# A change to a kernel

A Trainium2 kernel in raw Bass. Each change is traced through the code before it is run; then its result is given, and at the end why.

## The inputs

From the reference program:

~~~python
D_MODEL = 1024
BATCH = 1
SEQ = 512
DEPTH = 2
DEC_BATCH = 8
DEC_SEQ = 1
PAST_LEN = 2048
PAGE_SIZE = 128
N_MIXERS = 2
N_NSA_LAYERS = (DEPTH + 1) // 2
N_GLA_LAYERS = DEPTH // 2
NSA_HEADS = 16
NSA_HEAD_DIM = D_MODEL // NSA_HEADS
NSA_KV_HEADS = 4
NSA_GROUP = NSA_HEADS // NSA_KV_HEADS
NSA_Q_COLS = NSA_HEADS * NSA_HEAD_DIM
NSA_KV_COLS = 2 * NSA_KV_HEADS * NSA_HEAD_DIM
NSA_GATE_OFF = NSA_Q_COLS + 3 * NSA_KV_COLS
NSA_PROJ = NSA_GATE_OFF + 3 * NSA_HEADS
CMP_BLK = 64
SEL_BLK = 64
N_SEL = 16
WINDOW = 512
WIN_Q_BLK = 128
SEL_Q_BLK = 32
ATTN_SCALE = NSA_HEAD_DIM ** -0.5
ROPE_THETA = 10000.0
NEG_INF = -1e30
SEL_FORCE = 1e4
GLA_HEADS = 4
GLA_DK = D_MODEL // 2
GLA_DV = D_MODEL
GLA_DK_HEAD = GLA_DK // GLA_HEADS
GLA_DV_HEAD = GLA_DV // GLA_HEADS
GLA_RANK = 16
GLA_TAU = 16.0
GLA_CHUNK = 32
GLA_SCALE = GLA_DK_HEAD ** -0.5
GLA_PROJ = 2 * GLA_DK + 2 * GLA_DV + GLA_RANK
D_FF = -(-8 * D_MODEL // (3 * 256)) * 256
DN_ALPHA = (2.0 * DEPTH) ** 0.25
~~~

The reference program's inputs, by name, type and shape:

~~~text
x_prompt: float32 [1, 512, 1024]
x_sample: float32 [8, 1, 1024]
cache_cmp_kv: float32 [1, 160, 128, 2, 4, 64]
cache_slc_kv: float32 [1, 160, 128, 2, 4, 64]
cache_win_kv: float32 [1, 8, 512, 2, 4, 64]
state_gla: float32 [1, 8, 4, 128, 256]
page_table: int32 [8, 16]
nsa_w_in: float32 [1, 1024, 2608]
nsa_b_gate: float32 [1, 48]
nsa_pe_cmp: float32 [1, 64, 2, 64]
nsa_w_cmp1: float32 [1, 64, 2, 64, 64]
nsa_w_cmp2: float32 [1, 2, 64, 64]
nsa_w_out: float32 [1, 1024, 1024]
gla_w_in: float32 [1, 1024, 3088]
gla_w_gate2: float32 [1, 16, 512]
gla_b_gate2: float32 [1, 512]
gla_norm_g: float32 [1, 1024]
gla_w_out: float32 [1, 1024, 1024]
ffn_w_gu: float32 [2, 1024, 5632]
ffn_w_down: float32 [2, 2816, 1024]
ln_g: float32 [2, 2, 1024]
ln_b: float32 [2, 2, 1024]
~~~

## The kernel

This version passes the check below. Parts that the changes do not touch are left out, as marked.

~~~python
from collections import namedtuple
from contextlib import ExitStack
import numpy as np
import concourse.bass as bass
from concourse import mybir
ALU = mybir.AluOpType
ACT = mybir.ActivationFunctionType
AX = mybir.AxisListType
F32 = mybir.dt.float32
F32R = mybir.dt.float32r
I32 = mybir.dt.int32
BF16 = mybir.dt.bfloat16
U32 = mybir.dt.uint32
P = 128
D_MODEL = 1024
KT = D_MODEL // P
SEQ = 512
TILES = SEQ // P
NB = 8
NTOK = SEQ + NB
# ... lines 21 to 24 left out
PAGES = PAST // PAGE
N_POOL = 160
HEADS = 16
G = 4
R = 4
D = 64
BLK = 64
WIN = 512
# ... lines 33 to 42 left out
GH = 4
CH = 32
# ... lines 45 to 52 left out
class Chain:
    def __init__(self, eng, sem):
        self.eng, self.sem, self.n = eng, sem, 0
# ... lines 56 to 59 left out
class Semaphores:
    def __init__(self, nc):
        self.nc, self.all = nc, []
    def new(self, name):
        self.all.append(self.nc.alloc_semaphore(name))
# ... lines 65 to 77 left out
def phase_project(nc, io, ps, xT, X, S, cst):
    RAWS, SLOTS = RAW, 3
# ... lines 80 to 89 left out
    with ExitStack() as ctx:
        def sb(name, shape, dt=F32):
            return ctx.enter_context(nc.sbuf_tensor(name, shape, dt))
        def sem(name):
            return cst["sems"].new(name)
        raw = cst["raw"]
        high, low = sb("pw_high", [P, SLOTS, KT, P], F32R), sb("pw_low", [P, SLOTS, KT, P], F32R)
# ... lines 97 to 108 left out
        w_in = [sem("pw_in%d" % s) for s in range(RAWS)]
# ... lines 110 to 149 left out
        def _(sp):
# ... lines 151 to 153 left out
            for u in range(NU):
                if u >= RAWS:
                    sp.wait_ge(low_done, u - RAWS + 1)
                if u < QT:
                    j, r = u // R, u % R
                    for a in range(2):
                        sp.dma_start(raw[:, u % RAWS, :, 64 * a:64 * a + 64], Wq[:, :, j, a, r, :])\
                            .then_inc(w_in[u % RAWS], 16)
                else:
                    sp.dma_start(raw[:, u % RAWS], W[:, :, column(u):column(u) + P]).then_inc(w_in[u % RAWS], 16)
# ... lines 164 to 172 left out
            sp.dma_start(raw[:, NU % RAWS, :, 0:48], W[:, :, 2560:2608]).then_inc(w_in[NU % RAWS], 16)
# ... lines 174 to 189 left out
        def _(pool):
# ... lines 191 to 194 left out
            def take_low(u):
                pool.wait_ge(high_done, u + 1)
                nc.gpsimd.tensor_tensor(low[:, u % SLOTS], raw[:, u % RAWS], high[:, u % SLOTS].bitcast(F32),
                                        ALU.subtract).then_inc(low_done, 1)
            def x_low(n):
# ... lines 200 to 202 left out
                nc.gpsimd.tensor_tensor(X[1][part], xT[part], X[0][part].bitcast(F32), ALU.subtract).then_inc(xl_done, 1)
# ... lines 204 to 223 left out
        def _(pe):
# ... lines 225 to 279 left out
            pe.wait_ge(w_in[NU % RAWS], arrived(NU))
# ... lines 281 to 288 left out
        def _(act):
            def round_high(u):
                if u >= SLOTS:
                    act.wait_ge(proj_done, u - SLOTS + 1)
                act.wait_ge(w_in[u % RAWS], arrived(u))
                nc.scalar.copy(high[:, u % SLOTS], raw[:, u % RAWS]).then_inc(high_done, 1)
# ... lines 295 to 298 left out
            for n in range(2 * NT):
# ... lines 300 to 304 left out
                nc.scalar.copy(X[0][part], xT[part]).then_inc(xh_done, 1)
            for u in range(1, SLOTS):
                round_high(u)
            for u in range(NU):
# ... lines 309 to 316 left out
                nc.scalar.copy(halves(target(u)), ps[:, 2 * (u % 2):2 * (u % 2) + 2, 0:HALF]).then_inc(raw_done, 1)
# ... lines 318 to 329 left out
        def _(dve):
# ... lines 331 to 363 left out
            for a in range(2):
                own = slice(64 * a, 64 * a + 64)
# ... lines 366 to 376 left out
def phase_compress(nc, io, ps, S, cst):
# ... lines 378 to 382 left out
    NALL = NB * PAGES * G + XC
# ... lines 384 to 391 left out
    with ExitStack() as ctx:
        def sb(name, shape, dt=F32):
            return ctx.enter_context(nc.sbuf_tensor(name, shape, dt))
# ... lines 395 to 402 left out
        MAXC = COLS + XC
        other, pre, sig = (nc.alloc_sbuf_tensor_at("c_" + n, [P, 2, MAXC], F32,
                                                   offset=cst["raw_at"] + 8 * NALL + 8 * MAXC * i)
                           for i, n in enumerate(("other", "pre", "sig")))
        rows_sp, rows_act, rows_sw = ([sem("rows_%s%d" % (n, s)) for s in range(2)] for n in ("sp", "act", "sw"))
# ... lines 408 to 462 left out
        def _(act):
# ... lines 464 to 467 left out
            for n, (c, p) in enumerate(UN):
                own = slice(64 * c, 64 * c + 64)
                k = COLS + extra(n)
                if n == len(UN) - 1:
                    act.wait_ge(cst["cmp_out"], 16 * 4)
                    for g in range(G):
                        act.wait_ge(sT_done, g // 2 + 1)
                        nc.scalar.copy(sT[:, g], ps[:, 4 + g, :]).then_inc(sT_ready, 1)
# ... lines 476 to 482 left out
                nc.scalar.activation(sig[own, :, 0:k], pre[own, :, 0:k], ACT.Sigmoid).then_inc(sig_done, 1)
                read_ahead(act, n + 3, 1)
        @block.vector
        def _(dve):
# ... lines 487 to 501 left out
            def prompt_softmax():
# ... lines 503 to 511 left out
                nc.vector.tensor_tensor(sp_[:], sp_[:], mx[:].unsqueeze(2).to_broadcast([P, NP4, NPB]),
                                        ALU.subtract).then_inc(e_ready, 1)
# ... lines 514 to 524 left out
            for n, (c, p) in enumerate(UN):
# ... lines 526 to 529 left out
                own, far = slice(64 * c, 64 * c + 64), slice(64 - 64 * c, 128 - 64 * c)
# ... lines 531 to 540 left out
                if p == 0:
                    nc.vector.tensor_copy(other[own, 0, COLS:COLS + 1], bank[far, 0, COLS:COLS + 1]).then_inc(bias_done, 1)
# ... lines 543 to 545 left out
                nc.vector.tensor_copy(other[own, :, 0:k], bank[far, :, 0:k]).then_inc(other_done, 1)
# ... lines 547 to 550 left out
                nc.vector.scalar_tensor_tensor(out=pre[own, :, 0:k], in0=bank[own, :, 0:k], scalar=pe_bias[own],
                                               in1=other[own, :, 0:k], op0=ALU.add, op1=ALU.add).then_inc(pre_done, 1)
# ... lines 553 to 556 left out
                nc.vector.tensor_tensor(hid[own, :, p * COLS:(p + 1) * COLS], pre[own, :, 0:COLS],
                                        sig[own, :, 0:COLS], ALU.mult).then_inc(hid_done, 1)
# ... lines 559 to 626 left out
    kind, q, s = step
# ... lines 628 to 631 left out
        at = [(q * QB + b) * PAGES + s * SUBP + m for b in batches for m in range(SUBP)]
# ... lines 633 to 652 left out
def phase_cmp_attention(nc, io, ps, S, cst):
    NPB = SEQ // BLK
    COLS = NB * PAGES * G
    with ExitStack() as ctx:
        def sb(name, shape, dt=F32):
            return ctx.enter_context(nc.sbuf_tensor(name, shape, dt))
# ... lines 659 to 731 left out
        def _(act):
            act.wait_ge(pT_done, 1)
            nc.scalar.copy(pT[:], ps[:, 3, :].rearrange("p (t q) -> p t q", t=TILES))
            nc.scalar.copy(vn[:], ps[:, 7, :].rearrange("p (c q) -> p c q", c=4)).then_inc(pT_ready, 1)
# ... lines 736 to 776 left out
def phase_attention(nc, io, ps, X, S, cst, next_units):
# ... lines 778 to 793 left out
    def width(n):
        return (UN[n][1] + 1) * P
# ... lines 796 to 823 left out
    ORDER = []
# ... lines 825 to 835 left out
    dealt, ORDER, held, pair_open = ORDER, [], [], False
# ... lines 837 to 857 left out
    for at, x in enumerate(ORDER):
# ... lines 859 to 861 left out
        kind, n, f = step
# ... lines 863 to 867 left out
    with ExitStack() as ctx:
        def sb(name, shape, dt=F32):
            return ctx.enter_context(nc.sbuf_tensor(name, shape, dt))
# ... lines 871 to 893 left out
        at = S["qT_at"] + NPG * P * 4
# ... lines 895 to 910 left out
        def own(a):
# ... lines 912 to 1122 left out
        def _(act):
# ... lines 1124 to 1133 left out
            def out_high(n):
                p, t, _ = UN[n]
                act.wait_ge(o_done, n // 2 + 1)
                nc.scalar.copy(X[0][:, p, t * P:(t + 1) * P], o_raw[:, n // 2 % 2]).then_inc(o_high, 1)
# ... lines 1138 to 1155 left out
        def _(dve):
# ... lines 1157 to 1164 left out
            def gate(n):
# ... lines 1166 to 1252 left out
            for step in ORDER:
# ... lines 1254 to 1258 left out
                if kind == "qk" and 2 <= n < U + 2:
                    gate(n - 2)
# ... lines 1261 to 1272 left out
Unit = namedtuple("Unit", "W col k0 kc src what m first last dst")
Final = namedtuple("Final", "y gain shift sums mean var std")
FOLD = 256
# ... lines 1276 to 1282 stand in the diff
def gate_up_units(W, h0, nh):
    return [Unit(W, (h0 + m + up * FT) * P, 0, KT, "x", ("gate", "up")[up], m, True, True, None)
            for m in range(nh) for up in range(2)]
# ... lines 1286 to 1292 stand in the diff
            self.units += units
            self.first.append(at)
            n = len(units)
# ... lines 1296 to 1302 stand in the diff
        self.end = {p: i for i, p in enumerate(self.passes)}
        kinds = [self.units[u].what for u, _ in self.passes]
        self.kind = kinds
        self.gates = [kinds[:i].count("gate") for i in range(self.n + 1)]
        self.others = [i - g for i, g in enumerate(self.gates)]
        self.ups = [kinds[:i].count("up") for i in range(self.n + 1)]
    def cast_at(self, i):
        if i < 0:
            return range(min(RING, len(self.units)))
        u, hf = self.passes[i]
        return [u + RING] if hf == 1 and u + RING < len(self.units) else []
    def hidden_at(self, u, k, hf):
        stage = max(s for s, at in enumerate(self.first) if at <= u)
        return self.ups[self.end[(self.first[stage - 1] + 2 * k + 1, hf)]] + 1
    def norm_at(self, i, after):
        return [n for n, (_, _, e) in enumerate(self.norms) if min(e + after, self.n - 1) == i]
def folded_product(nc, bank, high, low, parts, k, n, at=None):
    at = k if at is None else at
    nc.tensor.matmul(bank[:, 0:2 * FOLD].rearrange("p (a n) -> p a n", a=2), high, parts[2][:, :, at, 0:FOLD],
                     start=(k == 0), stop=False)
    return nc.tensor.matmul(bank[:, FOLD:2 * FOLD], low, parts[0][:, at, 0:FOLD], start=False, stop=(k == n - 1))
def paired(t):
    return isinstance(t.W, tuple)
def load_unit(sp, raw, w_in, u, t):
    if paired(t):
        for a in range(2):
            for j in range(2):
                sp.dma_start(raw[64 * a:64 * a + 64, u % RAW, R * j:R * j + R],
                             t.W[a][:, j, :, t.col:t.col + P]).then_inc(w_in[u % RAW], 16)
# ... lines 1332 to 1338 stand in the diff
        NNORM -= 2
        before_last, first_half = norms[NNORM - 1][2], norms[NNORM][2]
        norms = norms[:NNORM]
# ... lines 1342 to 1354 stand in the diff
        sg, h = sb("silu", [P, 4, NTOK - FOLD]), sb("h", [P, 4, NTOK - FOLD])
        whole = sb("whole", [P, 2, FOLD])
        high_done, low_done, mm_done = sem("w_high"), sem("w_low"), sem("mm")
        silu_done, out_done, hh_done, hl_done = sem("silu"), sem("out"), sem("h_high"), sem("h_low")
        dve_own, gate_sum = sem("dve_own"), sem("gate_sum")
# ... lines 1360 to 1363 left out
            sem(n) for n in ("ytr", "y_sum", "y_mean", "y_sq", "y_std", "y_rstd", "y_part", "y_done", "y_tabs", "y_out"))
        block = ctx.enter_context(nc.Block())
        def arrived(u):
# ... lines 1367 to 1376 stand in the diff
            else:
                eng.wait_ge(low_done, u + 1 - cast)
        def last_in(s):
            return max(u for u in range(NU) if (u + TURN) % RING == s)
        def width(hf):
            return SPLIT[hf][1] - SPLIT[hf][0]
        def cols(hf):
            return slice(*SPLIT[hf])
        def norm_at(i, after):
            return [n for n in walk.norm_at(i, after) if n < NNORM]
        def y_bank(t, f):
            return (6, 6, 6, 0, 2)[t] + f
# ... lines 1389 to 1397 stand in the diff
            if i < begun:
                eng.wait_ge(cst["pre_mm"], i + 1)
            else:
                eng.wait_ge(mm_done, i + 1 - begun)
# ... lines 1402 to 1438 left out
        def _(pool):
            def take_low(u):
                k = units[u].kc
                pool.wait_ge(high_done, u + 1 - cast)
                nc.gpsimd.tensor_tensor(low(u)[:, 0:k], raw[:, u % RAW, 0:k], high(u)[:, 0:k].bitcast(F32),
                                        ALU.subtract).then_inc(low_done, 1)
            for i in range(-1, NPASS):
                for n in norm_at(i, 5):
                    c = cols(norms[n][1])
                    for k in range(KT):
                        pool.wait_ge(xh_done, n * KT + k + 1)
                        nc.gpsimd.tensor_tensor(X[1][:, k, c], xT[:, k, c], X[0][:, k, c].bitcast(F32),
                                                ALU.subtract).then_inc(xl_done, 1)
# ... lines 1452 to 1454 left out
            if then is not None:
                for u in range(AHEAD):
                    pool.wait_ge(cst["pre_high"][then[0]], u + 1)
                    nc.gpsimd.tensor_tensor(cst["w_low"][:, u], raw[:, u], cst["w_high"][:, u].bitcast(F32),
                                            ALU.subtract).then_inc(cst["pre_low"][then[0]], 1)
        @block.tensor
        def _(pe):
# ... lines 1462 to 1475 left out
            def turn(t):
                if t == 0:
                    pe.wait_ge(centred, 2 * NNORM)
                    pe.wait_ge(std_done, NNORM)
                    pe.wait_ge(out_done, walk.others[first_half + 1])
                elif t == 2:
                    pe.wait_ge(out_done, walk.others[NPASS])
# ... lines 1483 to 1495 left out
            for i, (u, hf) in enumerate(passes):
# ... lines 1497 to 1504 left out
                if i < begun:
                    continue
                if hf == 0 or (u, 0) in passes[0:begun]:
                    split(pe, u)
                if i >= STAT:
                    j = i - STAT
                    if walk.kind[j] == "gate":
                        pe.wait_ge(silu_done, walk.gates[j + 1])
                    else:
                        pe.wait_ge(out_done, walk.others[j + 1])
                c = cols(hf)
                for k in range(t.kc):
                    at = t.k0 + k if t.src == "x" else k
                    if t.src == "h" and t.m == 0:
                        pe.wait_ge(hl_done, walk.hidden_at(u, k, hf))
                    if i in fresh:
# ... lines 1521 to 1527 stand in the diff
                    ins = nc.tensor.matmul(psum(i), low(u)[:, k, :], a[0][:, at, c], start=False, stop=(k == t.kc - 1))
                ins.then_inc(mm_done, 1)
            for n, (_, _, e) in enumerate(norms):
# ... lines 1531 to 1538 left out
        def _(act):
            def round_high(u):
                k = units[u].kc
                if u >= RING:
                    made(act, walk.end[(u - RING, 1)])
                act.wait_ge(w_in[u % RAW], arrived(u))
                nc.scalar.copy(high(u)[:, 0:k], raw[:, u % RAW, 0:k]).then_inc(high_done, 1)
# ... lines 1546 to 1555 left out
            def hidden_high(i):
                u, hf = passes[i]
                j = walk.ups[i]
                act.wait_ge(out_done, walk.others[i + 1])
                nc.scalar.copy(H[0][:, units[u].m, cols(hf)], h[:, j % 4, 0:width(hf)]).then_inc(hh_done, 1)
# ... lines 1561 to 1581 left out
            for i in range(-1, NPASS):
# ... lines 1583 to 1599 left out
                for n in norm_at(i, 4):
# ... lines 1601 to 1606 left out
                    for k in range(KT + 1):
                        if k < KT:
                            shift_of(n, k)
                        if k:
                            act.wait_ge(normed, n * KT + k)
                            nc.scalar.copy(X[0][:, k - 1, c], xT[:, k - 1, c]).then_inc(xh_done, 1)
            if then is not None:
                for u in range(AHEAD):
                    made(act, walk.end[(last_in(u), 1)])
                    act.wait_ge(cst["w_in"][then[0]][u], 16)
                    nc.scalar.copy(cst["w_high"][:, u], raw[:, u]).then_inc(cst["pre_high"][then[0]], 1)
            if store is not None:
                turned(2)
                turned(3)
                deviation(2)
                turned(4)
                deviation(3)
# ... lines 1624 to 1635 stand in the diff
                nc.vector.tensor_scalar(store.mean[r, t:t + 1], store.sums[r, t, 0:1], store.sums[r, t, 1:2],
                                        -1.0 / D_MODEL, ALU.add, ALU.mult).then_inc(y_mean, 1)
            def normed_by_token(t):
                r = slice(0, rows_of(t))
# ... lines 1640 to 1651 left out
            for i, (u, hf) in enumerate(passes):
                t, w, c = units[u], width(hf), cols(hf)
# ... lines 1654 to 1659 left out
                elif t.what == "up":
                    j = walk.ups[i]
                    up = psum(i)
                    if hf == 0:
                        made(dve, i)
                        up = whole[:, 0]
                        if walk.others[i]:
                            dve.wait_ge(out_done, walk.others[i])
# ... lines 1668 to 1674 left out
                    nc.vector.tensor_tensor(H[1][:, t.m, c], h[:, j % 4, 0:w], H[0][:, t.m, c].bitcast(F32),
                                            ALU.subtract).then_inc(hl_done, 1)
# ... lines 1677 to 1682 left out
                elif t.what == "res":
# ... lines 1684 to 1686 left out
                    if hf == 0:
                        add = whole[:, 1]
                        if walk.others[i]:
                            dve.wait_ge(out_done, walk.others[i])
# ... lines 1691 to 1697 left out
                    if t.last and t.m and (store is None or i <= before_last):
                        dve.wait_ge(out_done, walk.others[i + 1])
# ... lines 1700 to 1705 left out
                for n in norm_at(i, 1):
                    w, c = width(norms[n][1]), cols(norms[n][1])
                    dve.wait_ge(mean_done, n + 1)
                    for q in range(2):
                        x = xT[:, 4 * q:4 * q + 4, c]
                        nc.vector.tensor_tensor(x, x, wide(ps[:, STAT, 0:w], 4), ALU.subtract).then_inc(centred, 1)
# ... lines 1712 to 1737 left out
def phase_gla(nc, io, ps, xT, X, T, cst, r_units, next_units):
    NT = len(ROWS)
    NCH = SEQ // CH
    CPT = P // CH
    SS, EARLY, LOW0, LM = 6, 3, 3072, 32
    SLOTS = CPT + 1
    NR = len(r_units)
    KV = [(t, hp) for t in range(TILES) for hp in range(2)]
# ... lines 1746 to 1748 left out
    ORDER = [("low", 0), ("pass", 0), ("zs", 0)]
# ... lines 1750 to 1754 left out
    for b in range(NB):
# ... lines 1756 to 1761 left out
        if b in (0, 1, 3, 4, 6):
            ORDER.append(("pass", 8 + (0, 1, 3, 4, 6).index(b)))
        if b:
            ORDER.append(("so", b - 1))
    ORDER += [("pass", 13), ("so", NB - 1), ("sfin", 0), ("att", 0), ("att", 1)]
    for t in range(TILES):
        ORDER.append(("kv", 2 * t))
        if t:
            ORDER += [("rec", t - 1), ("norm", t - 1)]
        else:
# ... lines 1772 to 1778 stand in the diff
            ORDER += [("pass", 15), ("silu", 0)]
        if 1 <= t < TILES - 1:
            ORDER.append(("att", t + 1))
        ORDER += [("o", t), ("sq", t)]
# ... lines 1783 to 1789 stand in the diff
    for step in ORDER:
        if step == ("kv", 2):
            banks = (0, 1, 6, 7)
        FILL[step] = n
        for f in range(fills(step)):
            at = banks[n % len(banks)]
            BANK.append((at, used.get(at, 0)))
            used[at] = used.get(at, 0) + 1
            n += 1
    with ExitStack() as ctx:
        def sb(name, shape, dt=F32):
# ... lines 1801 to 1810 stand in the diff
        st = nc.alloc_sbuf_tensor_at("g_state", [P, SLOTS, GH, 256], F32, offset=ep_at)
        lowT = nc.alloc_sbuf_tensor_at("g_lowT", [P, NTOK], F32, offset=ep_at)
        wg = nc.alloc_sbuf_tensor_at("g_w_gate2", [P, 512], F32, offset=ep_at + 2080)
        wl = cst["w_low_rank"]
        ends = sb("ends", [P, GH, NCH])
        ki = lb
        ks = a[:].rearrange("p h n -> p (h n)")[:, 0:GH * SEQ].rearrange("p (h n) -> p h n", h=GH)
        ksn = z[:].rearrange("p h n -> p (h n)")[:, 0:GH * SEQ].rearrange("p (t h n) -> p t h n", t=TILES, h=GH)
        att_at = nc.sbuf_base
        att = sb("att", [P, 2, GH, P])
        HI, LO = slice(0, NB), slice(32, 32 + NB)
        vs = nc.alloc_sbuf_tensor_at("g_vs", [32 + NB, D_MODEL], F32R, offset=att_at)
        pick = nc.alloc_sbuf_tensor_at("g_pick", [32 + NB, NB, P], F32R, offset=ep_at + 4 * 2 * GH * SEQ)
        mask, reset = sb("mask", [P, P], I32), sb("reset", [P, SEQ])
        sst_at = nc.sbuf_base
        early = sb("s_state", [P, EARLY, GH, 256])
        late = nc.alloc_sbuf_tensor_at("g_s_late", [P, SS - EARLY, GH, 256], F32, offset=T["o_at"] + 4096)
# ... lines 1828 to 1831 left out
        raw, w_in = cst["raw"], cst["w_in"]["g"]
        high, low = cst["w_high"], cst["w_low"]
# ... lines 1834 to 1837 left out
        high_done, low_done, mm_done, r_act, r_dve = (sem(n) for n in ("high", "low", "mm", "r_act", "r_dve"))
        fill_done, fill_out = sem("fill"), {i: sem("fill_out%d" % i) for i in (0, 1, 6, 7)}
        soft, logsig, lb_ready, ep_done, ends_done, d_ready, as_done, q_ready, en_done, k_ready, ed_done, ks_ready = (
            sem(n) for n in ("soft", "logsig", "lb", "ep_done", "ends", "d", "as_done", "q_scaled", "en", "k_scaled", "ed",
                             "ks_scaled"))
        spread, decayed, s_done, so_done, so_out = (sem(n) for n in ("spread", "decayed", "s_done", "so", "so_out"))
        kv_done, st_done, att_zero = sem("kv"), sem("st"), sem("att_zero")
# ... lines 1845 to 1847 left out
        ach, vch = sem("achain"), sem("vchain")
        block = ctx.enter_context(nc.Block())
        q, k = T["qk"][:, 0:GH, 0:SEQ], T["qk"][:, GH:2 * GH, 0:SEQ]
# ... lines 1851 to 1856 stand in the diff
            at, n = BANK[FILL[step] + f]
            eng.wait_ge(fill_out[at], n + 1)
        def evicted(eng, i):
# ... lines 1860 to 1863 left out
        def split(eng, u):
            if u < AHEAD:
                eng.wait_ge(cst["pre_low"]["g"], u + 1)
            else:
                eng.wait_ge(low_done, u + 1 - AHEAD)
        def filled(eng, step, f=0):
            eng.wait_ge(fill_done, FILL[step] + f + 1)
        def left(ins, step, f=0):
            ins.then_inc(fill_out[bank(step, f)], 1)
        def width(i):
            lo, hi = G_SPLIT[PASSES[i][1]]
            return hi - lo
# ... lines 1876 to 1880 left out
        def _(sp):
# ... lines 1882 to 1893 left out
            for u in range(RAW + AHEAD, NR):
                split(sp, u - RAW)
                load_unit(sp, raw, w_in, u, r_units[u])
            filled(sp, ("vt", 1 + 2 * TILES))
# ... lines 1898 to 1903 left out
                    sp.wait_ge(s_out[b % SS], 16 * (b // SS + 1))
                    sp.wait_ge(so_done, b + 1)
                    state_in(b + SS)
# ... lines 1907 to 1912 stand in the diff
                sp.wait_ge(s_out[s], 16 * len(range(s, NB, SS)))
            sp.wait_ge(p_out, 16)
        @block.gpsimd
        def _(pool):
            def take_low(u):
                pool.wait_ge(high_done, u + 1 - AHEAD)
                nc.gpsimd.tensor_tensor(low[:, u % AHEAD], raw[:, u % RAW], high[:, u % AHEAD].bitcast(F32),
                                        ALU.subtract).then_inc(low_done, 1)
            nc.gpsimd.memset(wg[:], 0.0).then_inc(wg_zero, 1)
            nc.gpsimd.memset(vs[0:LO.start].bitcast(F32), 0.0).then_inc(vs_zero, 1)
            for step in ORDER:
                kind, n = step
                if kind == "sfin":
                    pool.wait_ge(spread, 2 * NB)
                    nc.gpsimd.memset(att[:], 0.0).then_inc(att_zero, 1)
                if kind == "pass" and n % 2 == 1 and n // 2 + AHEAD < NR:
                    take_low(n // 2 + AHEAD)
                if kind == "qd":
                    filled(pool, ("vt", 1 + 2 * TILES))
                    nc.gpsimd.memset(qd[:], 0.0).then_inc(qd_zero, 1)
                if kind in ("gate", "sgate"):
                    at = cols(n) if kind == "gate" else slice(SEQ, NTOK)
                    pool.wait_ge(*((xh_done, n + 1) if kind == "gate" else (sxh_done, 1)))
                    nc.gpsimd.tensor_tensor(X[1][:, :, at], o[:, :, at], X[0][:, :, at].bitcast(F32),
# ... lines 1937 to 1945 stand in the diff
                at, n = BANK[FILL[step] + f]
                if n:
                    pe.wait_ge(fill_out[at], n)
# ... lines 1949 to 1951 left out
            def project(i):
# ... lines 1953 to 1957 left out
                out = ps[:, i % 2, 0:width(i)]
                for kk in range(KT):
                    nc.tensor.matmul(out, high[:, u % AHEAD, kk, :], X[0][:, kk, c], start=(kk == 0), stop=False)
                    nc.tensor.matmul(out, high[:, u % AHEAD, kk, :], X[1][:, kk, c], start=False, stop=False)
                    ins = nc.tensor.matmul(out, low[:, u % AHEAD, kk, :], X[0][:, kk, c], start=False, stop=(kk == KT - 1))
# ... lines 1963 to 2023 left out
            def update(u):
# ... lines 2025 to 2031 left out
                for c in range(CPT):
# ... lines 2033 to 2040 left out
                    ins.then_inc(kv_done, 1)
# ... lines 2042 to 2057 left out
            def turn_out(t):
                for f in range(2):
                    taken(pe, ("o", t), f)
                    at = fill(("oT", t), f)
# ... lines 2062 to 2070 left out
                ins.then_inc(fill_done, 1)
            def next_pass(u):
                pe.wait_ge(cst["pre_low"]["t1"], u + 1)
                pe.wait_ge(xh_done, 2)
# ... lines 2075 to 2081 stand in the diff
                    project(n)
                elif kind == "next":
                    next_pass(n)
                elif kind == "low":
# ... lines 2086 to 2114 left out
        def _(act):
            ch = Chain(act, ach)
            def round_high(u):
                act.wait_ge(mm_done, 2 * (u - AHEAD) + 2)
                act.wait_ge(w_in[u % RAW], arrived(u))
                nc.scalar.copy(high[:, u % AHEAD], raw[:, u % RAW]).then_inc(high_done, 1)
            for step in ORDER:
                kind, n = step
                if kind == "pass":
                    u, hf = PASSES[n]
                    if n not in BY_DVE:
                        act.wait_ge(mm_done, n + 1)
                        nc.scalar.copy(r[:, u, slice(*G_SPLIT[hf])], ps[:, n % 2, 0:width(n)]).then_inc(r_act, 1)
# ... lines 2128 to 2140 left out
                elif kind == "as":
                    act.wait_ge(logsig, 1)
                    nc.scalar.activation(as_[:], z[:, :, SEQ:NTOK], ACT.Exp, scale=1.0 / GLA_TAU).then_inc(as_done, 1)
                elif kind == "decay":
                    act.wait_ge(lb_ready, 1)
                    nc.scalar.activation(ep[:], lb[:], ACT.Exp, scale=1.0 / GLA_TAU).then_inc(ep_done, 1)
                elif kind == "scale_q":
                    act.wait_ge(d_ready, 1)
                    act.wait_ge(ep_done, 1)
                    nc.scalar.activation(ki[:], lb[:], ACT.Exp, scale=-1.0 / GLA_TAU).then_inc(en_done, 1)
# ... lines 2151 to 2182 left out
                elif kind == "norm":
# ... lines 2184 to 2193 left out
                elif kind == "gate":
                    taken(act, ("oT", n), 0)
                    taken(act, ("oT", n), 1)
                    act.wait_ge(mm_done, len(PASSES))
# ... lines 2198 to 2205 stand in the diff
                    nc.scalar.copy(X[0][:, :, SEQ:NTOK], o[:, :, SEQ:NTOK]).then_inc(sxh_done, 1)
                elif kind == "vs":
                    for c in range(2):
                        taken(act, ("vt", c))
                    act.wait_ge(vs_zero, 1)
                    nc.scalar.copy(vs[HI], v[0:NB, NT - 1, :]).then_inc(vs_done, 1)
        @block.vector
        def _(dve):
            ch = Chain(dve, vch)
            def states(u):
                t, hp = KV[u]
                for c in range(CPT):
                    j = t * CPT + c
                    dve.wait_ge(kv_done, CPT * u + c + 1)
                    if t and hp == 0 and c == 0:
                        filled(dve, ("o", t - 1), 1)
# ... lines 2222 to 2232 left out
            for step in ORDER:
# ... lines 2234 to 2251 left out
                elif kind == "pass" and n in BY_DVE:
                    u, hf = PASSES[n]
                    dve.wait_ge(mm_done, n + 1)
                    nc.vector.tensor_copy(r[:, u, slice(*G_SPLIT[hf])], ps[:, n % 2, 0:width(n)]).then_inc(r_dve, 1)
                elif kind == "logsig":
                    dve.wait_ge(soft, 1)
                    nc.vector.scalar_tensor_tensor(out=z[:], in0=z[:], scalar=0.0, in1=a[:], op0=ALU.min,
                                                   op1=ALU.subtract).then_inc(logsig, 1)
# ... lines 2260 to 2267 left out
                elif kind == "decay":
# ... lines 2269 to 2271 left out
                    nc.vector.tensor_tensor(d4, l4[:, :, :, CH - 1:CH].to_broadcast([P, GH, NCH, CH]), l4,
                                            ALU.subtract).then_inc(d_ready, 1)
# ... lines 2274 to 2294 left out
                elif kind == "qd":
                    dve.wait_ge(qd_zero, 1)
                    diag = qd[:].rearrange("p h b x -> p h (b x)")[:, :, 0:NB * 33 - 32:33]
                    nc.vector.tensor_scalar(diag, T["qk"][:, 0:GH, SEQ:NTOK], GSCALE, None, ALU.mult).then_inc(qd_ready, 1)
# ... lines 2299 to 2335 left out
                elif kind == "gate":
                    dve.wait_ge(silu, 1)
                    for f in range(2):
                        filled(dve, ("oT", n), f)
                        for x in range(4):
                            kk = 4 * f + x
# ... lines 2342 to 2346 left out
def shape_tables():
# ... lines 2348 to 2359 left out
    own = (q // HEADS == k // (PAGES * G)) & ((q % HEADS) // R == k % G)
# ... lines 2361 to 2377 left out
def feed_forward_stages(io, layer):
    gu, down = (io[n][layer].rearrange("(k p) n -> p k n", p=P) for n in ("ffn_w_gu", "ffn_w_down"))
    stages = []
# ... lines 2381 to 2384 left out
def build(nc, io):
    with ExitStack() as top:
        def sb(name, shape, dt=F32):
            return top.enter_context(nc.sbuf_tensor(name, shape, dt))
        ps = top.enter_context(nc.psum_tensor("ps", [P, 8, 512], F32))
        cst = {"ident": sb("ident", [P, P]), "in": top.enter_context(nc.semaphore("consts_in")), "n": 16,
               "window_out": top.enter_context(nc.semaphore("window_out"))}
        cst["ps"] = ps
        for part in ("sp", "sw"):
            cst["pages_" + part] = [top.enter_context(nc.semaphore("pages_%s%d" % (part, i))) for i in range(DEPTH)]
# ... lines 2395 to 2407 left out
        with nc.Block() as block, nc.sbuf_tensor("vec_rows", [VECS, P], F32) as rows, \
                nc.semaphore("vec_in") as vec_in, nc.semaphore("vec_tr") as vec_tr:
# ... lines 2410 to 2428 left out
        cst["raw"] = sb("w_raw", [P, RAW, KT, P])
        cst["raw_at"] = nc.sbuf_base - RAW * KT * P * 4
        cst["w_in"] = {n: [top.enter_context(nc.semaphore("w_in%d_%s" % (i, n))) for i in range(RAW)] for n in ("t0", "g", "t1")}
        cst["pre_high"], cst["pre_low"] = ({n: top.enter_context(nc.semaphore("pre_%s_%s" % (part, n))) for n in ("g", "t1")}
# ... lines 2433 to 2438 left out
        X = [x_parts[:, part] for part in range(2)] + [x_parts]
# ... lines 2440 to 2488 left out
        cst["w_high"], cst["w_low"] = (sb("w_%s_ahead" % n, [P, AHEAD, KT, P], F32R) for n in ("high", "low"))
# ... lines 2490 to 2494 left out
        final = Final([y_early[:, t] for t in range(2)] + [y_late[:, t] for t in range(len(ROWS) - 2)],
                      *(nc.alloc_sbuf_tensor_at("y_" + n, [P, D_MODEL], F32, offset=T["o_at"] + at)
# ... lines 2497 to 2501 left out
        stages = [(out_units, 0, KT)] + feed_forward_stages(io, 0) + \
            [(linear_units(Wg[:, :, 0:1024], KT, "x", "copy", T["qk"]), KT, 0),
             (linear_units(Wg[:, :, 1024:2048], KT, "x", "copy", T["o"]), 0, 0)]
        r_units = linear_units(Wg[:, :, 2048:3072], KT, "x", "copy", T["r"])
        kept = [tuple(io[n][0, b].rearrange("t a g d -> (t a g d)")[at * G * D * 2:(at + WIN - 1) * G * D * 2]
                      for n, at in (("new_win_s", 0), ("cache_win", 1))) for b in range(NB)]
        phase_trunk(nc, io, ps, cst, "t0", xT, X, H, stages, {0: 0, 6: 1}, None, early=RAW, moved=(cst["window_out"], kept),
                    then=("g", r_units, [(cst["w_low_rank"][:], Wg[:, :, 3056:3088])]))
        sems.recycle()
        out_units = linear_units(columns(io["gla_w_out"][0]), KT, "x", "res")
# ... lines 2512 to 2518 stand in the diff
         ("new_cmp_s", (1, NB, 1, 2, G, D)), ("new_slc_s", (1, NB, 1, 2, G, D)), ("new_win_s", (1, NB, WIN, 2, G, D)),
         ("new_gla_s", (1, NB, GH, 128, 256))]
_RENAME = {"cache_cmp_kv": "cache_cmp", "cache_slc_kv": "cache_slc", "cache_win_kv": "cache_win"}
# ... lines 2522 to 2526 left out
    data = {_RENAME.get(k, k): np.ascontiguousarray(v) for k, v in inputs.items()}
# ... lines 2528 to 2536 left out
~~~

## The check

Each version is built for the chip and then run in the instruction-level simulator with its race detector on. The run must end, and the outputs must be finite and agree with the reference within bounds. A version can fail by a data race, a semaphore race, a deadlock, NaN or inf, wrong values, a read of memory that it has not written, or a refusal by the build. The simulator fills memory that was never written with NaN and refuses most reads of bytes that still belong to an earlier tile.

## Change 1, to the kernel above

~~~diff
--- before.py
+++ after.py
@@ -1276,7 +1276,8 @@
 SPLIT = ((0, FOLD), (FOLD, NTOK))
 G_SPLIT = ((0, 256), (256, NTOK))
 LAST_ROWS = tuple((t * P, t * P + n) for t, n in enumerate(ROWS))
-RAW, RING, AHEAD, BEGUN = 4, 8, 2, 2
+RAW, RING, AHEAD, BEGUN, LOADED = 4, 8, 2, 4, 6
+BANK0 = 2
 STAT = 6
 def linear_units(W, n, src, what, dst=None):
     return [Unit(W, m * P, 0, KT, src, what, m, True, True, dst) for m in range(n)]
@@ -1286,7 +1287,7 @@
 def down_units(W, h0, nh):
     return [Unit(W, m * P, h0, nh, "h", "res", m, h0 == 0, h0 + nh == FT, None) for m in range(KT)]
 class Walk:
-    def __init__(self, stages, bounds):
+    def __init__(self, stages, bounds, begun):
         self.units, self.passes, self.norms, self.first = [], [], [], []
         for s, (units, head, tail) in enumerate(stages):
             at = len(self.units)
@@ -1296,7 +1297,10 @@
             self.passes += [(at + i, hf) for hf in range(2) for i in range(head)]
             self.passes += [(at + i, hf) for i in range(head, n - tail) for hf in range(2)]
             for hf in range(2):
-                self.passes += [(at + i, hf) for i in range(n - tail, n)]
+                mine = [(at + i, hf) for i in range(n - tail, n) if (at + i, hf) not in self.passes]
+                if s == 0 and hf == 0 and begun:
+                    mine.insert(begun, (0, 1))
+                self.passes += mine
                 if s in bounds:
                     self.norms.append((bounds[s], hf, len(self.passes) - 1))
         self.n = len(self.passes)
@@ -1332,7 +1336,7 @@
     else:
         sp.dma_start(raw[:, u % RAW, 0:t.kc], t.W[:, t.k0:t.k0 + t.kc, t.col:t.col + P]).then_inc(w_in[u % RAW], 16)
 def phase_trunk(nc, io, ps, cst, name, xT, X, H, stages, bounds, store, early=0, cast=0, begun=0, moved=None, then=None):
-    walk = Walk(stages, bounds)
+    walk = Walk(stages, bounds, begun)
     units, passes, norms = walk.units, walk.passes, walk.norms
     NU, NPASS, NNORM = len(units), walk.n, len(norms)
     if store is not None:
@@ -1342,13 +1346,14 @@
     TURN = -NU % RING if then is not None else 0
     hidden_read = max(i for i, (u, _) in enumerate(passes) if units[u].src == "h")
     src = {"x": X, "h": H}
+    bank0 = BANK0 if begun else 0
     with ExitStack() as ctx:
         def sb(n, shape, dt=F32):
             return ctx.enter_context(nc.sbuf_tensor(n + "_" + name, shape, dt))
         def sem(n):
             return cst["sems"].new(n + "_" + name)
         raw, w_in = cst["raw"], cst["w_in"][name]
-        own_high, own_low = sb("w_high", [P, RING - AHEAD, KT, P], F32R), sb("w_low", [P, RING - AHEAD, KT, P], F32R)
+        own = sb("w_own", [P, RING - AHEAD, 2, KT, P], F32R)
         sq = sb("ln_sq", [P, KT, NTOK - FOLD])
         total = sb("ln_sum", [P, 2, NTOK - FOLD])
         sd = sb("ln_sd", [P, NTOK - FOLD])
@@ -1367,10 +1372,10 @@
             return sum(64 if paired(units[v]) else 16 for v in range(u % RAW, u + 1, RAW))
         def high(u):
             s = (u + TURN) % RING
-            return cst["w_high"][:, s] if s < AHEAD else own_high[:, s - AHEAD]
+            return cst["w_high"][:, s] if s < AHEAD else own[:, s - AHEAD, 0]
         def low(u):
             s = (u + TURN) % RING
-            return cst["w_low"][:, s] if s < AHEAD else own_low[:, s - AHEAD]
+            return cst["w_low"][:, s] if s < AHEAD else own[:, s - AHEAD, 1]
         def split(eng, u):
             if u < cast:
                 eng.wait_ge(cst["pre_low"][name], u + 1)
@@ -1389,9 +1394,9 @@
         def rows_of(t):
             return LAST_ROWS[t][1] - LAST_ROWS[t][0]
         def psum(i):
-            return ps[:, (i + begun) % STAT, 0:width(passes[i][1])]
+            return ps[:, (i + bank0) % STAT, 0:width(passes[i][1])]
         def both_parts(i):
-            return ps[:, (i + begun) % STAT, 0:2 * FOLD].rearrange("p (a n) -> p n a", a=2)
+            return ps[:, (i + bank0) % STAT, 0:2 * FOLD].rearrange("p (a n) -> p n a", a=2)
         def gates_folded(i):
             return sum(walk.kind[j] == "gate" and passes[j][1] == 0 for j in range(i + 1))
         def made(eng, i):
@@ -1521,7 +1526,7 @@
                         pe.wait_ge(xl_done, fresh[i] * KT + k + 1)
                     a = src[t.src]
                     if hf == 0:
-                        ins = folded_product(nc, ps[:, (i + begun) % STAT], high(u)[:, k, :], low(u)[:, k, :], a, k, t.kc, at)
+                        ins = folded_product(nc, ps[:, (i + bank0) % STAT], high(u)[:, k, :], low(u)[:, k, :], a, k, t.kc, at)
                         continue
                     nc.tensor.matmul(psum(i), high(u)[:, k, :], a[0][:, at, c], start=(k == 0), stop=False)
                     nc.tensor.matmul(psum(i), high(u)[:, k, :], a[1][:, at, c], start=False, stop=False)
@@ -1624,12 +1629,12 @@
                 deviation(4)
         @block.vector
         def _(dve):
-            own = 0
+            steps = 0
             def after(ins):
-                nonlocal own
-                own += 1
+                nonlocal steps
+                steps += 1
                 ins.then_inc(dve_own, 1)
-                dve.wait_ge(dve_own, own)
+                dve.wait_ge(dve_own, steps)
             def mean_by_token(t):
                 r = slice(0, rows_of(t))
                 dve.wait_ge(y_sum, 2 * t + 2)
@@ -1772,7 +1777,7 @@
             ORDER.append(("pass", 14))
         ORDER.append(("kv", 2 * t + 1))
         if t == TILES - 1:
-            ORDER.append(("next", 0))
+            ORDER += [("next", 0), ("ahead", 0)]
         if t:
             ORDER += [("oT", t - 1), ("gate", t - 1)]
         else:
@@ -1783,7 +1788,8 @@
         if t == 1:
             ORDER += [("sT", 0), ("sgate", 0)]
     ORDER.append(("next", 1))
-    ORDER += [("rec", TILES - 1), ("norm", TILES - 1), ("oT", TILES - 1), ("gate", TILES - 1)]
+    ORDER += [("rec", TILES - 1), ("norm", TILES - 1), ("oT", TILES - 1), ("next", 2), ("next", 3),
+              ("gate", TILES - 1)]
     def fills(step):
         return {"low": 2, "zs": 1, "z": 1, "vt": 1, "kt": 1, "att": 1, "o": 2, "oT": 2, "sT": 1}.get(step[0], 0)
     FILL, BANK, n, banks, used = {}, [], 0, (6, 7), {}
@@ -1801,10 +1807,12 @@
             return ctx.enter_context(nc.sbuf_tensor("g_" + name, shape, dt))
         def sem(name):
             return cst["sems"].new("g_" + name)
+        own_at = -(-nc.sbuf_base // 32) * 32
+        z = sb("z", [P, GH, NTOK])
+        lb = sb("lb", [P, GH, SEQ])
+        own = nc.alloc_sbuf_tensor_at("g_w_own", [P, BEGUN - AHEAD, 2, KT, P], F32R, offset=own_at)
         v = sb("v", [P, NT, D_MODEL])
-        z = sb("z", [P, GH, NTOK])
         as_ = sb("as", [P, GH, NB])
-        lb = sb("lb", [P, GH, SEQ])
         ep_at = nc.sbuf_base
         ep, a = sb("ep", [P, GH, SEQ]), sb("a", [P, GH, NTOK])
         sb("state_tail", [P, 992])
@@ -1851,6 +1859,15 @@
         vT, o, r = T["o"], T["o"], T["r"]
         qd = nc.alloc_sbuf_tensor_at("g_qd", [P, GH, NB, 32], F32, offset=T["o_at"])
         SPREAD, SO = 2, 5
+        def next_parts(u):
+            return (cst["w_high"][:, u], cst["w_low"][:, u]) if u < AHEAD else (own[:, u - AHEAD, 0], own[:, u - AHEAD, 1])
+        def next_high(act, u):
+            act.wait_ge(cst["w_in"]["t1"][u], 64 if paired(next_units[u]) else 16)
+            nc.scalar.copy(next_parts(u)[0], raw[:, u]).then_inc(cst["pre_high"]["t1"], 1)
+        def next_low(pool, u):
+            pool.wait_ge(cst["pre_high"]["t1"], u + 1)
+            nc.gpsimd.tensor_tensor(next_parts(u)[1], raw[:, u], next_parts(u)[0].bitcast(F32),
+                                    ALU.subtract).then_inc(cst["pre_low"]["t1"], 1)
         def bank(step, f=0):
             return BANK[FILL[step] + f][0]
         def taken(eng, step, f=0):
@@ -1907,6 +1924,9 @@
             split(sp, NR - 1)
             for u in range(RAW):
                 load_unit(sp, raw, cst["w_in"]["t1"], u, next_units[u])
+            for u in range(RAW, LOADED):
+                sp.wait_ge(cst["pre_low"]["t1"], u - RAW + 1)
+                load_unit(sp, raw, cst["w_in"]["t1"], u, next_units[u])
             sp.wait_ge(st_done, 2 * GH * NCH // 2)
             sp.dma_start(io["new_gla_p"][0, 0].rearrange("h k v -> k h v"), st[:, (NCH - 1) % SLOTS]).then_inc(p_out, 16)
             for s in range(SS):
@@ -1937,9 +1957,10 @@
                                             ALU.subtract).then_inc(xl_done, 1)
                 if step == ("gate", 0):
                     for u in range(AHEAD):
-                        pool.wait_ge(cst["pre_high"]["t1"], u + 1)
-                        nc.gpsimd.tensor_tensor(cst["w_low"][:, u], raw[:, u], cst["w_high"][:, u].bitcast(F32),
-                                                ALU.subtract).then_inc(cst["pre_low"]["t1"], 1)
+                        next_low(pool, u)
+                if kind == "ahead":
+                    for u in range(AHEAD, BEGUN):
+                        next_low(pool, u)
         @block.tensor
         def _(pe):
             def fill(step, f=0):
@@ -2075,7 +2096,7 @@
                 pe.wait_ge(xl_done, 3)
                 pe.wait_ge(st_done, 8 * (len(KV) - 1) + 2 * (u + 1))
                 for kk in range(KT):
-                    ins = folded_product(nc, ps[:, BEGUN + u], cst["w_high"][:, u, kk, :], cst["w_low"][:, u, kk, :], X, kk, KT)
+                    ins = folded_product(nc, ps[:, BANK0 + u], next_parts(u)[0][:, kk, :], next_parts(u)[1][:, kk, :], X, kk, KT)
                 ins.then_inc(cst["pre_mm"], 1)
             for kind, n in ORDER:
                 if kind == "pass":
@@ -2198,8 +2219,12 @@
                     nc.scalar.copy(X[0][:, :, cols(n)], o[:, :, cols(n)]).then_inc(xh_done, 1)
                     if n == 0:
                         for u in range(AHEAD):
-                            act.wait_ge(cst["w_in"]["t1"][u], 64 if paired(next_units[u]) else 16)
-                            nc.scalar.copy(cst["w_high"][:, u], raw[:, u]).then_inc(cst["pre_high"]["t1"], 1)
+                            next_high(act, u)
+                elif kind == "ahead":
+                    act.wait_ge(kv_done, CPT * len(KV))
+                    filled(act, ("att", TILES - 1))
+                    for u in range(AHEAD, BEGUN):
+                        next_high(act, u)
                 elif kind == "sgate":
                     taken(act, ("sT", 0))
                     act.wait_ge(mm_done, len(PASSES))
@@ -2512,7 +2537,7 @@
         phase_gla(nc, io, ps, xT, X, T, cst, r_units, out_units)
         sems.recycle()
         phase_trunk(nc, io, ps, cst, "t1", xT, X, H, [(out_units, 0, KT)] + feed_forward_stages(io, 1), {0: 2, 6: 3}, final,
-                    early=RAW, cast=AHEAD, begun=BEGUN)
+                    early=LOADED, cast=BEGUN, begun=BEGUN)
 _OUTS = [("y_p", (1, SEQ, D_MODEL)), ("y_s", (NB, 1, D_MODEL)),
          ("new_cmp_p", (1, 1, SEQ, 2, G, D)), ("new_slc_p", (1, 1, SEQ, 2, G, D)), ("new_win_p", (1, 1, WIN, 2, G, D)),
          ("new_gla_p", (1, 1, GH, 128, 256)),
~~~

### Trace

1. The hunks in order.
   - Constants: BEGUN 2→4, LOADED=6, BANK0=2.
   - `Walk` takes `begun`, moves pass (0,1) to index `begun` of stage 0, and drops it from the later list.
   - Trunk: `bank0` replaces `begun` in three bank formulas. `own_high` and `own_low` merge into `own` [P,6,2,KT,P]. A DVE counter is renamed.
   - GLA ORDER: `ahead` follows `next 0`; `next 2` and `next 3` follow `oT 3`.
   - GLA memory: `z` and `lb` go ahead of `v`, and `g_w_own` lies over them. Helpers are `next_parts`, `next_high` and `next_low`.
   - SP loads t1 units 4 and 5. Pool and ACT gain `ahead`; PE writes bank `BANK0 + u`.
   - The t1 call has early=6, cast=4, begun=4.

2. Pass list of t1, stage 0 (n=8, tail=8). The hf 0 list is (0,0)…(7,0), and `insert(4,(0,1))` gives (0,0),(1,0),(2,0),(3,0),(0,1),(4,0)…(7,0), nine entries. The hf 1 list omits (0,1), leaving seven. The total stays 16. Norm ends move from 7, 15 to 8, 15. t0 has begun=0 and inserts nothing.

3. Banks. `psum(i)` is (i+2)%6: passes 0–3 use 2,3,4,5, pass 4 uses 0, pass 5 uses 1, pass 6 uses 2. PE at pass 6 waits `out_done` at `others[1]`, the drain of pass 0. GLA writes `ps[:, BANK0 + u]` for u=0..3, banks 2..5, which agree.

4. Are GLA's banks 4 and 5 free at `next 2` and `next 3`? The fills use 6,7 and later 0,1,6,7. The wait is `st_done >= 8 * 7 + 2 * (u + 1)`: 58, 60, 62, 64. SP's own total is `2 * GH * NCH // 2` = 64, so u=3 waits for every state update and can be met. The bank written by chunk c sits in omitted lines; two increments per chunk fit bank 2+c, and 64 covers any mapping for u=3.

5. Does `own` match across phases? In GLA, `own_at` is the rounded base before any GLA tensor, and in the trunk `w_own` is the first tensor. With `then=None`, TURN=0, so units 2 and 3 have s=2,3 and read `own[:, 0]` and `own[:, 1]`, parts 0 and 1. The per-slot stride is 2·8·128·4 = 8192 bytes in both. The data are written under the other name at the same bytes.

6. What lies under `g_w_own`? Its size is 2·8192 = 16384 bytes. `z` is 4·520·4 = 8320 and `lb` 8192, together 16512, so it ends inside `lb` and does not reach `v`. Live contents are `ksn` (over z) and `ki` (over lb). ACT waits `kv_done >= CPT * len(KV)` = 32, all eight updates of four, so PE has finished with `ksn`. It also waits `filled(act, ("att", TILES - 1))`: the att 3 bank is evicted, so its matmuls have read their operands. Later readers of `lb` would be in omitted lines; none is printed. Total space is unchanged, since the trunk merge keeps 6·2·4096 bytes.

7. Split of units 2 and 3. ACT waits `w_in["t1"][u]` at 16 (out units are unpaired) and copies to high, pre_high becoming 3, 4. Pool waits pre_high u+1, subtracts, and pre_low becomes 3, 4. Both operands are in SBUF, legal for GpSimd.

8. Raw slots. Unit 4 enters slot 0 after pre_low>=1 and unit 5 enters slot 1 after 2. Pool's subtraction followed ACT's copy, so both readers are finished. Can ACT's wait for 16 meet unit 4's increments? No: unit 4 is issued only after that wait has passed. In t1, `arrived(4)` = 32 covers units 0 and 4. SP resumes at 6 if the omitted loop begins at `early`; `split(sp, 2)` then waits pre_low>=3, already met.

9. Deadlock search.
   - Around kv 7 the order is kv 7, next 0, ahead, oT 2, gate 2, o 3, sq 3, next 1, rec 3, norm 3, oT 3, next 2, next 3, gate 3.
   - ACT at `ahead` needs kv 7 from PE, which precedes it and needs only DVE's draining.
   - PE at `next 2` needs pre_low 3, produced at `ahead`, before ACT and Pool reach gate 3. `xh_done` 2 comes from gates 0 and 1, and `xl_done` 3 from gates 0, 1 and sgate.
   - SP now holds `new_gla_p` behind pre_low 2, which arises at gate 0 from loads already issued. No circle appears.

10. Counts in t1. `made` uses pre_mm for i<4 (up to 4), then `mm_done` i-3. Pool waits `high_done` u+1-4, so unit 4 is the first to be cast. `cast_at(4)` returns [8]; `round_high(8)` waits the end of (0,1), pass 4. Unit 8's load waits `split(sp, 4)`, low_done 1, produced by the initial casts. The next hf 1 pass, (1,1) at 9, casts unit 9, so counts stay in unit order.

11. Do the LayerNorm buffers survive the shorter gap? Previously hf 0 ended at 7, pass 8 was (0,1) with m=0, and DVE waited `mean_done` at `norm_at(i, 1)`, i=8, before (1,1) at 9. Now hf 0 ends at 8, pass 9 is (1,1) with m=1, and the wait at i=9 follows DVE's work on that pass. The branch `if t.last and t.m and ...` therefore runs for m=1 of hf 1 before DVE has seen `mean_done` 1. If it writes the slice of `total` that PE's mean product reads, nothing printed orders them, except `made(dve, 9)` should that product precede pass 9 on PE. The slice index and PE's position are both in omitted lines, and `total` has two slices. This place stays open.

12. Does the early (0,1) itself disturb hf 0? It writes xT tile 0 in columns 256 onward, disjoint from hf 0, and `t.m` = 0 skips the sum branch. Centring at i=9 touches only hf 0 columns, while pass 9 writes hf 1. X for stage 1 is made at 12 and 13, before pass 16.

13. Weighing. Banks, counts, layouts and raw slots close on printed lines. The riskiest new overlay is `g_w_own` on `z` and `lb`, closed by the kv_done 32 wait and the att 3 wait. The one open danger is a data race on `total` at pass 9, resting on unseen indexing. No fault is established by printed lines, so the forecast is that the version passes, with a data race as the main alternative.

Verdict before the run: it passes the check (chance of passing: 62 in 100).

### Result

The version read memory that it had not written, or went out of bounds.

~~~text
RuntimeError: Attempt to read data for sbuf tensor w_own_t1 (id: 150) accessed memory that's potentially conflicting with
  - g_w_own_21528 (line 1813, 
~~~

## Trying a fix

The message, cut after "line 1813", refuses a read through `w_own_t1` (id 150) of bytes belonging to `g_w_own_21528`. In GLA, `next_high` and `next_low` write units 2 and 3 through `g_w_own`. In t1 the preset counts exclude those units from new casts, yet `high(2)` and `low(2)` return `own[:, 0]` of the trunk's separate tensor, so pass (2,1), index 10, reads bytes which that tensor never wrote. The change's line `own = sb("w_own", ...)` gives the space a second owner. A repair must read units 2 and 3 through the tensor that wrote them. Selecting it in `high` and `low` covers both parts and leaves units 10 and 11 to the trunk's tensor. Units 0 and 1 already share `cst["w_high"]` and `cst["w_low"]`, so they need no edit.

~~~diff
--- before.py
+++ after.py
@@ -1373,8 +1373,8 @@
         def high(u):
             s = (u + TURN) % RING
-            return cst["w_high"][:, s] if s < AHEAD else own[:, s - AHEAD, 0]
+            return cst["w_high"][:, s] if s < AHEAD else (cst["w_begun"] if u < cast else own)[:, s - AHEAD, 0]
         def low(u):
             s = (u + TURN) % RING
-            return cst["w_low"][:, s] if s < AHEAD else own[:, s - AHEAD, 1]
+            return cst["w_low"][:, s] if s < AHEAD else (cst["w_begun"] if u < cast else own)[:, s - AHEAD, 1]
         def split(eng, u):
             if u < cast:
@@ -1812,4 +1812,5 @@
         lb = sb("lb", [P, GH, SEQ])
         own = nc.alloc_sbuf_tensor_at("g_w_own", [P, BEGUN - AHEAD, 2, KT, P], F32R, offset=own_at)
+        cst["w_begun"] = own
         v = sb("v", [P, NT, D_MODEL])
         as_ = sb("as", [P, GH, NB])
~~~

Units 2 and 3 are now written and read through one tensor, while `w_own_t1` still reserves their bytes, and unit 10 is rounded only after pass (2,1) has been made. No count, address or space total changes, and t0 with `cast=0` keeps its own tensor. The main remaining risk is the open one of step 11, `total` at pass 9, which the stop may have hidden. It rests on left-out lines, so a pass is likelier than not. Chance of passing: 74 in 100.

The patched version passed the check.

The run confirms that one handle for units 2 and 3 satisfies the check, race detector included; the patched version was not run on a chip. The patch only quiets the ownership check: on the printed lines every instruction and address stays, and nothing of the change is given up. "Pass (2,1), index 10" is inferred from the pass list, since the message names no instruction. "Never wrote" holds only up to that pass: units 10 and 11 refill these slots through `w_own_t1`.

## Why change 1 failed

The rule is the simulator's, from the check as stated: most reads of bytes that still belong to an earlier tile are refused, even where the address and the values are right.

Before the change the handover between the phases was two units, both in `cst["w_high"]` and `cst["w_low"]`, and the trunk filled its own slots before it read them.

The repair moves no data. On the printed lines the bases look equal, so a chip would read the right weights (not run).

The trace in hindsight. Step 5 went wrong. It wrote down the deciding fact, "The data are written under the other name at the same bytes", and treated matching addresses and strides as enough. The check also needs the reading tensor to own the bytes.

Step 13 repeated the error when it said that the layouts close on printed lines and that no fault is established by them. It named the overlay on `z` and `lb` as the riskiest. Its two waits settle when the old contents die, and they say nothing about the handover to the trunk. Step 6 also misread one of them: `filled` waits on `fill_done`, so the att 3 bank is filled by then, not evicted; the wait for an eviction is `taken`, on `fill_out`. Its conclusion that the matmuls have read their operands still follows.

Step 11's doubt about `total` concerns a pass order that the patched version keeps. That version passed the race detector, so no race was found there in simulation. The pass list of step 2, the banks of step 3 and the counts of step 10 hold on recount.

To carry over. When one phase prepares data for the next, check that the later read uses the same tensor object as the write. A second tensor may lie over the same bytes, but most reads through it of what the first tensor wrote are refused by this simulator even when address, stride and order all agree.
